# A change to a kernel

A Trainium2 kernel in raw Bass. Each change is traced through the code before it is run; then its result is given, and at the end why.

## The inputs

From the reference program:

~~~python
D_MODEL = 1024
BATCH = 1
SEQ = 512
DEPTH = 1
DEC_BATCH = 8
DEC_SEQ = 4
PAST_LEN = 256
PAGE_SIZE = 128
MIX_WIDTH = D_MODEL
ATTN_WIDTH = MIX_WIDTH // 2
SSM_WIDTH = MIX_WIDTH - ATTN_WIDTH
DIFF_HEAD_DIM = 64
N_DIFF_HEADS = ATTN_WIDTH // (2 * DIFF_HEAD_DIM)
SSM_GROUP = 16
N_SSM_GROUPS = SSM_WIDTH // SSM_GROUP
SSM_STATE = 64
N_MEM = 256
N_MEM_HEADS = 4
MEM_HEAD_DIM = D_MODEL // N_MEM_HEADS
D_FF = -(-8 * D_MODEL // (3 * 256)) * 256
IN_COLS = 3 * ATTN_WIDTH + SSM_WIDTH
Q_BLOCK = 128
RMS_EPS = 1e-6
DT_MIN = 1e-3
DT_MAX = 1e-1
kernel_name = "hybrid_diffattn_s5_memory_decoder_step"
~~~

The reference program's inputs, by name, type and shape:

~~~text
x_prompt: float32 [1, 512, 1024]
x_sample: float32 [8, 4, 1024]
mem_prompt: float32 [1, 256, 1024]
cache_k: float32 [1, 20, 128, 4, 128]
cache_v: float32 [1, 20, 128, 4, 128]
page_table: int32 [8, 2]
state_ssm_re: float32 [1, 8, 32, 64]
state_ssm_im: float32 [1, 8, 32, 64]
cache_mem_k: float32 [1, 8, 256, 4, 256]
cache_mem_v: float32 [1, 8, 256, 4, 256]
g_mix_pre: float32 [1, 1024]
g_mix_post: float32 [1, 1024]
w_in: float32 [1, 1024, 2048]
lam_q1: float32 [1, 64]
lam_k1: float32 [1, 64]
lam_q2: float32 [1, 64]
lam_k2: float32 [1, 64]
g_subln: float32 [1, 128]
ssm_lam_re: float32 [1, 32, 64]
ssm_lam_im: float32 [1, 32, 64]
ssm_log_dt: float32 [1, 32]
ssm_b_re: float32 [1, 32, 64, 16]
ssm_b_im: float32 [1, 32, 64, 16]
ssm_c_re: float32 [1, 32, 16, 64]
ssm_c_im: float32 [1, 32, 16, 64]
ssm_d: float32 [1, 32, 16]
w_glu: float32 [1, 512, 512]
g_ssm_out: float32 [1, 512]
w_out: float32 [1, 1024, 1024]
g_mem_pre: float32 [1, 1024]
g_mem_post: float32 [1, 1024]
g_mem_kv: float32 [1, 1024]
w_mq: float32 [1, 1024, 1024]
w_mk: float32 [1, 1024, 1024]
w_mv: float32 [1, 1024, 1024]
w_mo: float32 [1, 1024, 1024]
g_ffn_pre: float32 [1, 1024]
g_ffn_post: float32 [1, 1024]
w_gate: float32 [1, 1024, 2816]
w_up: float32 [1, 1024, 2816]
w_down: float32 [1, 2816, 1024]
~~~

## The kernel

This version passes the check below. Parts that the changes do not touch are left out, as marked.

~~~python
import math
import numpy as np
import concourse.bass as bass
from concourse import mybir
from concourse.alu_op_type import AluOpType as ALU
from contextlib import ExitStack
F32 = mybir.dt.float32
F32R = mybir.dt.float32r
I32 = mybir.dt.int32
ACT = mybir.ActivationFunctionType
AX_X = mybir.AxisListType.X
P = 128
D = 1024
KT = D // P
NP_TOK = 512
DB, DT = 8, 4
NS_TOK = DB * DT
TOK = NP_TOK + NS_TOK
HALF = TOK // 2
# ... lines 20 to 31 left out
EPS = 1e-6
LAM_INIT = 0.8 - 0.6 * math.exp(-0.3 * 0)
NEG = -1e30
Y_RSTD = 0
EPS_COL = 51
D_NM, D_L, D_R, D_MX = 52, 54, 56, 58
# ... lines 38 to 45 left out
RING = 8
GROUP = 4
# ... lines 48 to 65 left out
def build(nc, A, O):
# ... lines 67 to 72 left out
    S = sem
# ... lines 74 to 80 left out
    TOKB = TOK * 4
    Y0 = take(KT * TOKB)
    yT = at("yT", [P, KT, TOK], F32, Y0)
    W_RAW, W_HI, W_LO = take(16384), take(16384), take(16384)
# ... lines 85 to 90 left out
    TMP = take(4 * TOKB)
    sq = at("sq", [P, 2, TOK], F32, TMP)
    tt = at("tt", [P, 2, TOK], F32, TMP + 2 * TOKB)
# ... lines 94 to 96 left out
    RSTD = take(TOKB)
    rstd = at("rstd", [P, TOK], F32, RSTD)
    par = at("par", [P, N_PAR], F32, take(N_PAR * 4))
    small = at("small", [P, 64], F32, take(256))
# ... lines 101 to 107 left out
    x_hi = at("x_hi", [P, KT, TOK], F32R, B0)
    x_lo = at("x_lo", [P, KT, TOK], F32R, B0 + KT * TOKB)
# ... lines 110 to 121 left out
    sqacc_y = at("sqacc_y", [P, TOK], F32, B0 + 17408)
# ... lines 123 to 195 left out
    ring_hi = at("ring_hi", [P, RING, 512], F32R, W_HI)
    ring_lo = at("ring_lo", [P, RING, 512], F32R, W_LO)
    w_sum = at("w_sum", [P, 3, 512], F32, C0 + 87040)
    x_sum = at("x_sum", [P, 3, 2, 4, HALF], F32R, C0 + 60928)
    x_sum_f = at("x_sum_f", [P, 3, 2, 4, HALF], F32, C0 + 60928)
    x_sum4 = at("x_sum4", [P, 4, HALF], F32, C0 + 8192)
# ... lines 202 to 206 left out
    pall = ctx.enter_context(nc.psum_tensor("pall", [P, 8, 512], F32))
    def bank(i):
        return pall[:, i, :]
    def banks(i):
        return pall[:, i:i + 2, :].rearrange("p a b -> p (a b)")[:, 0:TOK]
    def halves(i):
        return pall[:, i:i + 2, 0:HALF]
# ... lines 214 to 223 left out
    def add_units(name, cols_list, kts=KT, cols=256, k_parts=1):
        first = len(units)
# ... lines 226 to 228 left out
        return first
# ... lines 230 to 236 left out
    U_FFN = len(units)
    assert U_FFN == 29
    PAIRS = DFF // 256
    DOWN_C = D // 256
    sev = []
    for first in range(0, PAIRS, GROUP):
        pairs = range(first, min(first + GROUP, PAIRS))
        sev += [(what, p, 4) for p in pairs if p for what in ("gate", "up")]
        sev += [("down", (first // GROUP, c), len(pairs)) for c in range(DOWN_C)]
    LAST_DOWN = (PAIRS - 1) // GROUP
    def sev_slot(n):
        return (U_FFN + n) % 2
# ... lines 249 to 255 stand in the diff
    G_CUT = (slice(0, 2), slice(2, 5), slice(5, 7))
    def quarters(n):
        np_ = sev[n][2]
        return w_raw[:, sev_slot(n), 0:2 * np_ * 256].rearrange("p (j k m c) -> p j k m c", k=2, m=2, c=P)
    def quarter(n, k, m):
        return quarters(n)[:, :, k, m, :]
    def w_part(t, n):
# ... lines 263 to 269 stand in the diff
        if what == "down":
            return z_down[:, 2 * at_[1], :], z_down[:, 2 * at_[1] + 1, :]
        if what == "up":
            return sq[:, 0, :], sq[:, 1, :]
        return gate_tile(at_, 0), gate_tile(at_, 1)
    def input_made(t):
        return x_sum_f[:, 2, 0] if t == 1 else x_sum_f[:, t, 1]
    def gate_tile(p, m):
        return gate_odd[m][:] if p % 2 else tt[:, m, :]
    H0, H1 = slice(0, HALF), slice(HALF, TOK)
# ... lines 280 to 285 left out
    J_MO = J_MQ + 8
    J_FFN = J_MO + 16
    assert J_FFN % 2 == 0
# ... lines 289 to 294 left out
    NORMS = [("ssmn", SF), ("n1", KT), ("n2", KT), ("n3", 2 * KT), ("n4", 2 * KT), ("n5", KT)]
    SPLIT, RESID, HALVED = ("ssmn", "n2", "n4"), ("n1", "n3"), ("n3", "n4")
    def counted(name, what, n):
        before = NORMS[:[x for x, _ in NORMS].index(name)]
        if name == "n3" and what in ("sq", "add"):
            return S("n3_" + what), n
        if what in ("sq", "add"):
            n += sum(t - (what == "add") * (2 if x in HALVED else 1) for x, t in before if x != "n3")
        elif what in ("hi", "lo"):
            n += sum(t for x, t in before if x in SPLIT)
        elif what in ("y", "r"):
            n += sum(t for x, t in before if x in RESID)
        else:
            n += sum(2 if x in HALVED else 1 for x, _ in before)
        return S("norm_" + what), n
    HALF_ORDER = [(4 * g + m, a) for g in range(2) for a in range(2) for m in range(4)]
    def in_half(a):
        return slice(a * HALF, (a + 1) * HALF)
# ... lines 313 to 380 left out
    w_hi_ready, w_lo_ready = S("w_hi_ready"), S("w_lo_ready")
    acc_full, acc_out = S("acc_full"), S("acc_out")
# ... lines 383 to 388 left out
    def _(sp_eng):
# ... lines 390 to 402 left out
        e.dma_start(xs_nat[0:NS_TOK, :], A["x_sample"].rearrange("b t d -> (b t) d")).then_inc(x_in, 16)
# ... lines 404 to 435 left out
        for kind, n in order:
# ... lines 437 to 442 left out
            elif kind == "m7":
                if n == 0:
                    ahead(U_GLU + 1)
                else:
                    e.wait_ge(acc_full, used(7))
# ... lines 448 to 455 left out
            elif kind == "ktr":
# ... lines 457 to 459 left out
                else:
                    e.dma_start(out_ks, k_tok[0:NS_TOK, 0, :]).then_inc(S(f"k_stored{n % 2}"), 16)
# ... lines 462 to 486 left out
            elif kind == "subln":
# ... lines 488 to 490 left out
                e.dma_start(x_res[0:NS_TOK, 4, :], A["x_sample"].rearrange("b t d -> (b t) d")).then_inc(x_in, 16)
# ... lines 492 to 496 left out
        e.wait_ge(acc_out, J_MQ)
# ... lines 498 to 501 left out
        e.wait_ge(acc_full, used(U_MQ - 1))
# ... lines 503 to 507 left out
        e.wait_ge(acc_full, used(U_MO - 1))
# ... lines 509 to 516 left out
        ahead(U_FFN - 3)
        gate = A["w_gate"][0].rearrange("(k p) c -> p k c", p=P)
        up = A["w_up"][0].rearrange("(k p) c -> p k c", p=P)
        e.wait_ge(S("dm_pv"), 2)
        for s_, w in enumerate((gate, up)):
            e.dma_start(wx_raw[:, s_, :].rearrange("p (k c) -> p k c", k=KT), w[:, :, 0:256]).then_inc(S("wx_in"), 16)
        ahead(U_FFN - 1)
# ... lines 524 to 530 stand in the diff
            else:
                src = (gate if what == "gate" else up)[:, :, at_ * 256:(at_ + 1) * 256]
            e.dma_start(w_raw[:, sev_slot(n), 0:2 * np_ * 256].rearrange("p (k c) -> p k c", k=2 * np_), src).then_inc(w_loaded[sev_slot(n)], 16)
            if n == 1:
                e.wait_ge(S("x_sum"), 4)
                e.dma_start(y_kept, yT[:]).then_inc(S("y_kept"), 16)
        e.wait_ge(S("y_kept"), 16)
        e.wait_ge(S("sev_p"), 7 * (len(sev) - DOWN_C))
        e.dma_start(y_back[:], y_kept).then_inc(S("y_kept"), 16)
        out_y = O["y_prompt"].rearrange("b (t p) d -> (b t) p d", p=P)
        for t in range(5):
# ... lines 542 to 544 left out
            else:
                store(O["y_sample"].rearrange("b t d -> (b t) d"), y_tok[0:NS_TOK, t, :])
# ... lines 547 to 551 left out
    def _(pool):
        e = pool
        def split_lo(n, kts, cols, i=None, per=0):
# ... lines 555 to 557 left out
            e.tensor_tensor(w_lo[:, n % 2, 0:w], w_raw[:, n % 2, 0:w], w_hi[:, n % 2, 0:w].bitcast(F32), ALU.subtract)\
                .then_inc(w_lo_ready, 1)
# ... lines 560 to 568 left out
        e.wait_ge(acc_out, 8)
# ... lines 570 to 575 left out
        for k in range(1, SF):
            e.wait_ge(*counted("ssmn", "sq", k + 1))
            if k == 1:
                e.tensor_tensor(sqacc[:], sq[:, 0, :], sq[:, 1, :], ALU.add).then_inc(S("norm_add"), 1)
            else:
                e.wait_ge(*counted("ssmn", "add", k - 1))
                e.tensor_tensor(sqacc[:], sqacc[:], sq[:, k % 2, :], ALU.add).then_inc(S("norm_add"), 1)
        e.wait_ge(w_lo_ready, U_OUT)
        for n in (U_OUT, U_OUT + 1):
            split_lo(n, *units[n][1:])
        for k in range(1, KT):
            e.wait_ge(*counted("n2", "sq", k + 1))
            if k == 1:
                e.tensor_tensor(sqacc[:], sq[:, 0, :], sq[:, 1, :], ALU.add).then_inc(S("norm_add"), 1)
            else:
                e.wait_ge(*counted("n2", "add", k - 1))
                e.tensor_tensor(sqacc[:], sqacc[:], sq[:, k % 2, :], ALU.add).then_inc(S("norm_add"), 1)
        e.wait_ge(w_lo_ready, U_MQ + 1)
        for n in range(U_MQ + 1, U_MO + 2):
            if n == U_MO:
                e.wait_ge(S("dm_pv"), 2)
            split_lo(n, *units[n][1:])
        def sev_lo(q):
            n, i = divmod(q, 7)
# ... lines 600 to 613 stand in the diff
        own = [0]
        def done(ins):
            own[0] += 1
            ins.then_inc(act_own, 1)
            e.wait_ge(act_own, own[0])
        def split_hi(n, kts, cols, i=None, per=0):
# ... lines 620 to 622 left out
            if n >= 2:
                e.wait_ge(acc_full, off * 2 + used(n - 2))
# ... lines 625 to 627 left out
        def hi_ahead(n):
            while todo[0] <= min(n, U_FFN - 1):
# ... lines 630 to 632 left out
        def square_glu(k):
# ... lines 634 to 636 left out
            e.activation(sq[:, k % 2, :], uT[:, k, :], ACT.Square, scale=0.5 * (SF * P) ** -0.5).then_inc(S("norm_sq"), 1)
        def gained(name, before, gbase, between=lambda k: None):
            for k in range(KT):
                if k:
                    between(k)
                e.wait_ge(*counted(before, "y", k + 1))
                e.activation(x_hi[:, k, :], yT[:, k, :], ACT.Copy, scale=par[:, gbase + k:gbase + k + 1]).then_inc(S("norm_hi"), 1)
                if k >= 2:
                    e.wait_ge(*(counted(name, "add", max(1, k - 2))))
                e.activation(sq[:, k % 2, :], yT[:, k, :], ACT.Square, scale=D ** -0.5).then_inc(S("norm_sq"), 1)
        def evac_squared(name, full, j, k, dst, gbase):
            e.wait_ge(acc_full, full)
            if k >= 2:
                e.wait_ge(*counted(name, "add", max(1, k - 2)))
            e.activation(two(sq[:, k % 2, :]), acc(j), ACT.Square, scale=D ** -0.5).then_inc(S("norm_sq"), 1)
            e.activation(two(dst), acc(j), ACT.Copy, scale=par[:, gbase + k:gbase + k + 1]).then_inc(acc_out, 1)
        def root(name):
# ... lines 654 to 656 left out
            e.activation(two(rstd[:]), halves(6), ACT.Sqrt, bias=small[:, EPS_COL:EPS_COL + 1]).then_inc(S("norm_root"), 1)
        def evac(j, dst, func=ACT.Copy, scale=1.0, n=HALF, full=None):
            e.wait_ge(acc_full, full or j + 1)
            src = acc(j) if n == HALF else bank(2 * (j % 2))[:, 0:n]
            e.activation(dst, src, func, scale=scale).then_inc(acc_out, 1)
# ... lines 662 to 695 left out
        e.activation(small[0:NS_TOK, 12:13], small[0:NS_TOK, 12:13], ACT.Sqrt).then_inc(S("x_root"), 1)
# ... lines 697 to 732 left out
        for kind, n in order:
# ... lines 734 to 797 left out
            elif kind == "exp":
# ... lines 799 to 801 left out
                for c in range(2):
                    ins = e.activation(a_s[:, n % 2, c, 0:nk], a_s[:, n % 2, c, 0:nk], ACT.Exp,
                                       bias=small[:, 28 + 2 * (n % 2) + c:29 + 2 * (n % 2) + c],
# ... lines 805 to 882 left out
        def memory_tokens(pr, t):
            e.wait_ge(acc_full, J_MK + 4 * pr + 2 + t + 1)
            e.activation((mk_tok if pr < 2 else mv_tok)[:, t, (pr % 2) * 512:(pr % 2 + 1) * 512], bank(2 * (pr % 2) + t), ACT.Copy)\
                .then_inc(acc_out, 1 if t else 3)
# ... lines 887 to 908 left out
        for kind, n in mem_order:
            if kind == "ma":
# ... lines 911 to 913 left out
                e.activation(m_p[:, n % 4, :], bank(4 + n % 2)[:, 0:NMEM], ACT.Exp, scale=MD ** -0.5,
                             bias=small[:, 28 + n % 4:29 + n % 4], accum_out=small[:, 32 + n % 4:33 + n % 4]).then_inc(S("att_exp"), 1)
# ... lines 916 to 924 left out
            elif kind == "dsm":
                e.wait_ge(S("ds_max"), 2 + 1)
                for t in range(2):
                    e.activation(dm_p[:, t, :], bank(3)[:, t * NMEM:(t + 1) * NMEM], ACT.Exp, scale=MD ** -0.5,
                                 bias=small[:, D_NM + t:D_NM + t + 1], accum_out=small[:, D_L + t:D_L + t + 1]).then_inc(S("ds_exp"), 1)
# ... lines 930 to 937 left out
        def evac_half(i):
            k, a = HALF_ORDER[i]
            e.wait_ge(acc_full, J_MO + i + 1)
            if i >= 4:
                e.wait_ge(*n3_add_after(i - 4))
            e.activation(q_half[:, i % 4, :], bank(i % 4)[:, 0:HALF], ACT.Square, scale=D ** -0.5).then_inc(S("n3_sq"), 1)
            e.activation(z_mo[:, k, in_half(a)], bank(i % 4)[:, 0:HALF], ACT.Copy, scale=par[:, G_MEM_POST + k:G_MEM_POST + k + 1]).then_inc(acc_out, 1)
        def root_half(name, src, a):
            e.wait_ge(*counted(name, "sum", a + 1))
            e.activation(columns(name, a), src[0:CHUNK, 300:304], ACT.Sqrt, bias=small[0:CHUNK, EPS_COL:EPS_COL + 1]).then_inc(S("norm_root"), 1)
        def rows_half(src, a):
            e.wait_ge(S("norm_rows"), 1 + 2 + a + 1)
            e.activation(rstd[:, in_half(a)], src[:, 0:HALF], ACT.Copy).then_inc(S("rstd_half"), 1)
# ... lines 951 to 953 left out
        def gained_half(a, k):
            e.wait_ge(*counted("n3", "y", 8 * a + k + 1))
            e.activation(x_hi[:, k, in_half(a)], yT[:, k, in_half(a)], ACT.Copy, scale=par[:, G_FFN_PRE + k:G_FFN_PRE + k + 1]).then_inc(S("norm_hi"), 1)
# ... lines 957 to 959 left out
            e.activation(q4_half[:, n % 4, :], yT[:, k, in_half(a)], ACT.Square, scale=D ** -0.5).then_inc(S("norm_sq"), 1)
        for i in range(13):
# ... lines 962 to 968 left out
            elif i == 11:
                e.activation(small[:, 60:61], small[:, EPS_COL:EPS_COL + 1], ACT.Sqrt)
# ... lines 971 to 985 left out
        def sev_hi(n, i):
            q = 7 * n + i
            if n == len(sev):
                return
            if q < RING:
                e.wait_ge(acc_full, J_FFN)
            else:
                e.wait_ge(S("sev_p"), q - RING + 1)
            if i in (1, 2, 4, 5):
                e.wait_ge(S("w_sum"), 4 * n + (None, 1, 3, None, 2, 4)[i])
            else:
                e.wait_ge(w_loaded[sev_slot(n)], 16 * ((U_FFN + n) // 2 + 1))
            e.activation(w_part(ring_hi[:, q % RING, :], n), sev_source(n, i), ACT.Copy).then_inc(S("sev_hi"), 1)
        def x_sum_hi(t):
            e.wait_ge(S("x_sum"), t + 1)
            if t == 3:
                e.wait_ge(acc_full, J_FFN + 8)
                e.activation(x_hi[:, 0:KT:2, H1], x_sum4[:], ACT.Copy).then_inc(S("x_sum_hi"), 1)
            else:
                if t == 2:
                    e.wait_ge(S("x_sum"), 4)
                    e.wait_ge(S("x_sum_lo"), 2)
                e.activation(x_sum[:, t, 0], input_made(t), ACT.Copy).then_inc(S("x_sum_hi"), 1)
        def sev_copy(n, i):
            what, at_, _ = sev[n]
            if what == "down" and at_[0]:
                return
            if i == 0:
                if what == "gate" and at_ > 1:
                    e.wait_ge(S("g_lo"), 3 * (at_ - 1))
                elif what == "up":
                    e.wait_ge(S("g_lo"), 3 * at_)
                elif what == "down" and at_[1] == 0:
                    e.wait_ge(S("y_kept"), 16)
            tiles, b = sev_tiles(n), sev_banks(n)
            e.wait_ge(S("sev_p"), 7 * n + i + 1)
# ... lines 1022 to 1028 stand in the diff
                e.wait_ge(S("sev_out"), 4 * sev.index(("gate", p, 4)) + 4)
            e.activation(gate_tile(p, m), gate_tile(p, m), ACT.Silu).then_inc(S("silu"), 1)
        def g_hi(p, i):
            e.wait_ge(S("g_made"), 3 * p + i + 1)
            at_ = G_CUT[i]
            e.activation(g_part[:, p % GROUP, at_, :], g_part_f[:, p % GROUP, 7 + at_.start:7 + at_.stop, :], ACT.Copy).then_inc(S("g_hi"), 1)
        def y_squares(n):
            c = sev[n][1][1]
            for m in range(2):
# ... lines 1038 to 1044 stand in the diff
                e.activation(zg[:, m, :], z_down[:, k, :], ACT.Copy, scale=par[:, G_FFN_POST + k:G_FFN_POST + k + 1]).then_inc(S("zg"), 1)
        for k in range(3):
            gained_half(1, k)
        root_half("n4", bank(6), 0)
        gained_half(1, 3)
# ... lines 1050 to 1052 left out
            gained_half(1, k)
        for i in range(3):
            sev_hi(0, i)
        root_half("n4", bank(7), 1)
        sev_hi(0, 3)
# ... lines 1058 to 1065 stand in the diff
        x_sum_hi(2)
        x_sum_hi(3)
        for n, (what, at_, np_) in enumerate(sev):
            before, p = sev[n - 1][:2] if n else ("none", 0)
            if before == "gate":
                silu(p, 0)
            elif before == "up":
                g_hi(p, 1)
            sev_copy(n, 0)
            sev_hi(n + 1, 0)
            if before == "gate":
                silu(p, 1)
            elif before == "up":
                g_hi(p, 2)
            sev_copy(n, 1)
            sev_hi(n + 1, 1)
# ... lines 1082 to 1098 stand in the diff
        own = [0]
        def done(ins):
            own[0] += 1
            ins.then_inc(dve_own, 1)
            e.wait_ge(dve_own, own[0])
        def mul(out, a, b):
            return e.tensor_tensor(out, a, b, ALU.mult)
        def add(out, a, b):
            return e.tensor_tensor(out, a, b, ALU.add)
        def sub(out, a, b):
            return e.tensor_tensor(out, a, b, ALU.subtract)
        def add_square(name, k):
            e.wait_ge(*counted(name, "sq", k + 1))
            if k == 1:
                add(sqacc[:], sq[:, 0, :], sq[:, 1, :]).then_inc(S("norm_add"), 1)
            else:
                e.wait_ge(*counted(name, "add", k - 1))
                add(sqacc[:], sqacc[:], sq[:, k % 2, :]).then_inc(S("norm_add"), 1)
# ... lines 1117 to 1119 left out
        def make_rstd(name):
            e.wait_ge(*counted(name, "root", 1))
            done(e.reciprocal(rstd[:], rstd[:]))
        def low_part(name, gbase, k):
            e.wait_ge(*counted(name, "hi", k + 1))
            e.scalar_tensor_tensor(out=x_lo[:, k, :], in0=yT[:, k, :], scalar=par[:, gbase + k:gbase + k + 1],
                                   in1=x_hi[:, k, :].bitcast(F32), op0=ALU.mult, op1=ALU.subtract).then_inc(S("norm_lo"), 1)
        lo_done = [0]
        def split_lo():
# ... lines 1129 to 1132 left out
            sub(w_lo[:, n % 2, 0:w], w_raw[:, n % 2, 0:w], w_hi[:, n % 2, 0:w].bitcast(F32)).then_inc(w_lo_ready, 1)
            lo_done[0] += 1
        e.memset(small[:, EPS_COL:EPS_COL + 1], EPS).then_inc(S("x_eps_ms"), 1)
# ... lines 1136 to 1142 left out
        e.tensor_scalar(small[:, 8:12], small[:, 0:4], 1.0 / D, EPS, ALU.mult, ALU.add).then_inc(S("x_eps_ms"), 1)
        e.tensor_scalar(small[0:NS_TOK, 12:13], small[0:NS_TOK, 4:5], 1.0 / D, EPS, ALU.mult, ALU.add).then_inc(S("x_eps_ms"), 1)
        e.wait_ge(S("x_root"), 1)
        e.reciprocal(small[:, 16:20], small[:, 8:12]).then_inc(S("x_rstd"), 1)
        e.reciprocal(small[0:NS_TOK, 20:21], small[0:NS_TOK, 12:13]).then_inc(S("x_rstd"), 1)
        e.wait_ge(S("x_rstd"), 2)
        e.wait_ge(S("x_ss"), 5)
        for t in XS_DVE:
            e.tensor_scalar(xs[:, t, :], x_nat[:, t, :], small[:, 16 + t:17 + t], None, ALU.mult).then_inc(S("xs_ready"), 1)
        e.wait_ge(S("par_full"), 1)
        done(e.tensor_copy(par[:], bank(0)[:, 0:N_PAR]))
        e.tensor_scalar(par[:, G_SSM:G_SSM + SF], par[:, G_SSM:G_SSM + SF], 0.5, None, ALU.mult).then_inc(S("par_ready"), 1)
# ... lines 1155 to 1184 left out
        def first_lo(half):
# ... lines 1186 to 1188 left out
            if half:
                ins.then_inc(w_lo_ready, 1)
        lo_done[0] = 1
        first_lo(0)
        for k in range(KT):
# ... lines 1194 to 1198 left out
            e.scalar_tensor_tensor(out=x_lo[:, k, :], in0=banks(X_BANKS[k]), scalar=par[:, G_MIX_PRE + k:G_MIX_PRE + k + 1],
                                   in1=x_hi[:, k, :].bitcast(F32), op0=ALU.mult, op1=ALU.subtract).then_inc(S("xs_lo"), 1)
# ... lines 1201 to 1205 left out
        def att_tail(n):
# ... lines 1207 to 1215 left out
            e.scalar_tensor_tensor(out=a_p[:, n % 2, 0:nk], in0=a_s[:, n % 2, 0, 0:nk], scalar=small[:, R + o:R + o + 1],
                                   in1=a_s[:, n % 2, 1, 0:nk], op0=ALU.mult, op1=ALU.add).then_inc(S("att_p"), 1)
        def ssm_low(k):
            e.wait_ge(*counted("ssmn", "hi", k + 1))
            e.scalar_tensor_tensor(out=ssm_lo[:, k, :], in0=uT[:, k, :], scalar=par[:, G_SSM + k:G_SSM + k + 1],
                                   in1=ssm_hi[:, k, :].bitcast(F32), op0=ALU.mult, op1=ALU.subtract).then_inc(S("norm_lo"), 1)
# ... lines 1222 to 1503 left out
        for k in range(KT):
            h = k // 2
            e.wait_ge(acc_full, J_MQ + k + 1)
            mul(two(qm[:, k, :]), acc(J_MQ + k), two(rstd[:])).then_inc(acc_out, 1)
            e.wait_ge(acc_out, J_MQ + k + 1)
            e.tensor_copy(dm_qz[:, :, k, 4 * h:4 * h + 4], qm[:, k, NP_TOK:TOK].rearrange("p (b t) -> p b t", t=DT)).then_inc(S("dmqz"), 1)
        def ma_tail(n):
# ... lines 1511 to 1513 left out
            e.tensor_scalar(m_p[:, o, :], m_p[:, o, :], small[:, R + o:R + o + 1], None, ALU.mult).then_inc(S("att_p"), 1)
        def ma_out(h):
            if h == 0:
                e.wait_ge(S("dmT_pe"), 32)
            for d in range(2):
# ... lines 1519 to 1521 left out
                sub(x_lo[:, 2 * h + d, 0:NP_TOK], bank(b), x_hi[:, 2 * h + d, 0:NP_TOK].bitcast(F32)).then_inc(S("ma_o"), 1)
        for kind, n in mem_order:
            if kind == "ma":
# ... lines 1525 to 1527 left out
                e.tensor_scalar(small[:, NM + o:NM + o + 1], small[:, MX + o:MX + o + 1], -MD ** -0.5, None, ALU.mult).then_inc(S("att_max"), 1)
# ... lines 1529 to 1534 left out
            elif kind == "dsm":
                e.wait_ge(S("dms"), 16)
                done(e.reduce_max(small[:, D_MX:D_MX + 2], bank(3).rearrange("p (t n) -> p t n", t=2), AX_X))
                e.tensor_scalar(small[:, D_NM:D_NM + 2], small[:, D_MX:D_MX + 2], -MD ** -0.5, None, ALU.mult).then_inc(S("ds_max"), 1)
            elif kind == "dsc":
                e.wait_ge(S("ds_exp"), 2 + 2)
                done(e.reciprocal(small[:, D_R:D_R + 2], small[:, D_L:D_L + 2]))
                for t in range(2):
                    e.tensor_scalar(dm_p[:, t, :], dm_p[:, t, :], small[:, D_R + t:D_R + t + 1], None, ALU.mult).then_inc(S("dp"), 1)
# ... lines 1544 to 1546 left out
            elif kind == "dot":
                t = n // 2
                e.wait_ge(S("dmoT"), n + 1)
                for h in (2 * (n % 2), 2 * (n % 2) + 1):
# ... lines 1551 to 1555 left out
                    sub(lo, src, hi.bitcast(F32)).then_inc(S("dmx"), 1)
        def split_lo_first(s_):
            e.wait_ge(S("wx_hi"), s_ + 1)
            sub(wx_lo[:, s_, :], wx_raw[:, s_, :], wx_hi[s_][:].bitcast(F32)).then_inc(S("wx_lo"), 1)
        def add_half(i):
            k, a = HALF_ORDER[i]
            e.wait_ge(*counted("n3", "sq", i + 1))
            if k == 1:
                add(sqacc[:, in_half(a)], q_half[:, (i - 1) % 4, :], q_half[:, i % 4, :]).then_inc(S("n3_add"), 1)
            elif k:
                if k > 4:
                    e.wait_ge(*counted("n3", "add", half_adds(i - 1)))
                else:
                    e.wait_ge(*counted("n3", "add", half_adds(HALF_ORDER.index((k - 1, a)))))
                add(sqacc[:, in_half(a)], sqacc[:, in_half(a)], q_half[:, i % 4, :]).then_inc(S("n3_add"), 1)
        def recip_half(name, a):
            e.wait_ge(*counted(name, "root", a + 1))
            e.reciprocal(columns(name, a), columns(name, a)).then_inc(S("norm_recip"), 1)
        def resid_half(a, k):
# ... lines 1575 to 1577 left out
            mul(t_half[:, n % 4, :], z_mo[:, k, in_half(a)], bank(4 + a)[:, 0:HALF]).then_inc(S("norm_r"), 1)
            e.wait_ge(*counted("n3", "r", n + 1))
            add(yT[:, k, in_half(a)], yT[:, k, in_half(a)], t_half[:, n % 4, :]).then_inc(S("norm_y"), 1)
        def low_half(a, k):
            n = 8 * a + k
            e.wait_ge(*counted("n4", "hi", n + 1))
            e.scalar_tensor_tensor(out=x_lo[:, k, in_half(a)], in0=yT[:, k, in_half(a)], scalar=par[:, G_FFN_PRE + k:G_FFN_PRE + k + 1],
                                   in1=x_hi[:, k, in_half(a)].bitcast(F32), op0=ALU.mult, op1=ALU.subtract).then_inc(S("norm_lo"), 1)
            e.wait_ge(*counted("n4", "sq", n + 1))
            if k == 1:
                add(sqacc[:, in_half(a)], q4_half[:, (n - 1) % 4, :], q4_half[:, n % 4, :]).then_inc(S("norm_add"), 1)
            elif k:
                e.wait_ge(*counted("n4", "add", 7 * a + k - 1))
                add(sqacc[:, in_half(a)], sqacc[:, in_half(a)], q4_half[:, n % 4, :]).then_inc(S("norm_add"), 1)
        lo_done[0] = U_MO + 2
        for i in range(12):
            add_half(i)
            if i == 5:
                e.wait_ge(w_lo_ready, U_MO + 2)
# ... lines 1597 to 1624 left out
        resid_half(1, 0)
        for k in range(1, KT):
            resid_half(1, k)
            low_half(1, k - 1)
            if k == 3:
# ... lines 1630 to 1656 stand in the diff
            gain = lambda k: par[:, G_FFN_PRE + k:G_FFN_PRE + k + 1]
            if t == 0:
                for j in range(4):
                    ins = e.tensor_scalar(t1[:, j, :], t1[:, j, :], gain(2 * j), None, ALU.mult)
            else:
                e.wait_ge(S("x_sum"), min(t, 2))
                for j in range(4):
                    k, a = ((1, 1), (0, 0), (1, 0))[t - 1]
                    ins = e.scalar_tensor_tensor(out=(t2, t3, x_sum4[:])[t - 1][:, j, :], in0=y[:, j, k, a, :], scalar=gain(2 * j + k),
                                                 in1=(t1, t2, t2)[t - 1][:, j, :], op0=ALU.mult, op1=ALU.subtract)
            ins.then_inc(S("x_sum"), 1)
# ... lines 1668 to 1676 stand in the diff
            sub(t3, b12, b22)
            done(sub(t1, b12, b11))
            done(sub(t2, b22, t1))
        def g_last(p):
            b21, t4, t2 = (g_part_f[:, p % GROUP, 7 + i, :] for i in (6, 5, 3))
            sub(t4, b21, t2).then_inc(S("g_made"), 1)
        def g_low(p, i):
            at_ = G_CUT[i]
            if i == 1:
                e.wait_ge(S("g_made"), 3 * p + 3)
            e.wait_ge(S("g_hi"), 3 * p + i + 1)
            sub(g_part[:, p % GROUP, 7 + at_.start:7 + at_.stop, :], g_part_f[:, p % GROUP, 7 + at_.start:7 + at_.stop, :],
# ... lines 1689 to 1700 stand in the diff
        def sev_evac(n):
            what, at_, _ = sev[n]
            u0, u1 = sev_tiles(n)
            A_, B_, C_ = sev_banks(n)
            out = S("sev_out")
            def ended(i):
                e.wait_ge(S("sev_p"), 7 * n + i + 1)
            if what == "up":
                p = at_
                g0, g1 = gate_tile(p, 0), gate_tile(p, 1)
                b11, b22, b21 = (g_part_f[:, p % GROUP, 7 + i, :] for i in (0, 1, 6))
# ... lines 1712 to 1714 left out
            add(u0[:, H0], u0[:, H0], B_).then_inc(out, 1)
            ended(4)
            add(u1[:, H1], u1[:, H1], A_).then_inc(out, 1)
            if what == "up":
                e.wait_ge(out, 4 * n + 1)
                mul(b11, u0[:, H0], g0[:, H0])
                e.wait_ge(out, 4 * n + 2)
                mul(b22, u1[:, H1], g1[:, H1]).then_inc(S("g_made"), 1)
# ... lines 1723 to 1728 stand in the diff
                e.wait_ge(out, 4 * n + 3)
                mul(u0, u0, rstd[:]).then_inc(S("gate_r"), 1)
                ended(6)
                mul(u1[:, H0], A_, rstd[:, H0]).then_inc(out, 1)
            elif what == "up":
                e.wait_ge(out, 4 * n + 3)
                done(mul(u0[:, H1], u0[:, H1], g0[:, H1]))
                g_sums(p)
                e.memset(small[:, 61:62], 0.0).then_inc(S("g_made"), 1)
                ended(6)
                mul(b21, A_, g1[:, H0]).then_inc(out, 1)
                e.wait_ge(out, 4 * n + 4)
                g_last(p)
            else:
                ended(6)
                if at_[0]:
                    add(u1[:, H0], u1[:, H0], A_).then_inc(out, 1)
                else:
                    e.tensor_copy(u1[:, H0], A_).then_inc(out, 1)
        def sev_add(n, i):
            b, tiles = sev_banks(n), sev_tiles(n)
            t = tiles[(0, 1, 0)[i]][:, (H0, H1, H1)[i]]
            e.wait_ge(S("sev_p"), 7 * n + i + 1)
# ... lines 1752 to 1783 stand in the diff
        for n, (what, at_, np_) in enumerate(sev):
            before, p = sev[n - 1][:2] if n else ("none", 0)
            adds = what == "down" and at_[0] > 0
# ... lines 1787 to 1792 stand in the diff
                g_low(p, 2)
            if adds:
                sev_add(n, 0)
            if n:
# ... lines 1797 to 1817 stand in the diff
        zg_out(KT - 1)
        e.wait_ge(*counted("n5", "root", 2))
        e.reciprocal(small[:, Y_RSTD:Y_RSTD + 4], small[:, Y_RSTD:Y_RSTD + 4])
        done(e.reciprocal(small[0:NS_TOK, Y_RSTD + 4:Y_RSTD + 5], small[0:NS_TOK, Y_RSTD + 4:Y_RSTD + 5]))
        e.wait_ge(S("zgT_out"), 2 * KT)
        for t in range(5):
            rows = P if t < 4 else NS_TOK
            e.wait_ge(S("yT_full"), t + 1)
            e.scalar_tensor_tensor(out=y_tok[0:rows, t, :], in0=y_tok[0:rows, t, :], scalar=small[0:rows, Y_RSTD + t:Y_RSTD + t + 1],
                                   in1=y_banks(t)[0:rows, :], op0=ALU.mult, op1=ALU.add).then_inc(S("y_ready"), 1)
    @block.tensor
    def _(pe):
# ... lines 1830 to 1835 left out
        def product(j, w_slot, cols, col, x_h, x_l, k_x, kts, first=True, last=True, k_off=0, ready=None):
            if first and j >= 2:
                e.wait_ge(acc_out, j - 1)
            for k in range(kts):
# ... lines 1840 to 1843 left out
                for w, x, s_, t_ in ((wh, x_h, True, False), (wh, x_l, False, False), (wl, x_h, False, True)):
                    for a in range(2):
                        ins = mm(acc(j)[:, a, :], w, x[:, k_x + k, a * HALF:(a + 1) * HALF],
                                 start=first and k == 0 and s_, stop=last and k == kts - 1 and t_)
            return ins
        def half_product(out, weights, m, a, at_k=None):
            for k in range(KT):
# ... lines 1851 to 1854 left out
                for w, x, s_, t_ in ((wh, x_hi, True, False), (wh, x_lo, False, False), (wl, x_hi, False, True)):
                    ins = mm(out[:, 0:HALF], w, x[:, k, in_half(a)], start=k == 0 and s_, stop=k == KT - 1 and t_)
            ins.then_inc(acc_full, 1)
        def unit(n, j, kts, cols, x_h, x_l, k_x=0, first=True, last=True, ready=None):
            e.wait_ge(w_lo_ready, n + 1)
            for m in range(cols // P):
                product(j + m, n % 2, cols, m * P, x_h, x_l, k_x, kts, first, last, ready=None if m else ready).then_inc(acc_full, 1)
# ... lines 1862 to 1890 left out
        def first_product(m, k):
            e.wait_ge(S("xs_lo"), k + 1)
            if k == 4:
                e.wait_ge(w_lo_ready, 1)
# ... lines 1895 to 1900 left out
        def first_unit():
# ... lines 1902 to 1907 left out
            for m in range(2):
                for k in (KT - 2, KT - 1):
                    ins = first_product(m, k)
                ins.then_inc(acc_full, 1)
        x_turn(0)
        x_turn(1)
        def s5_states(f):
            if f == 0:
                e.wait_ge(S("fir_out"), 1 + 4)
                e.wait_ge(acc_out, 4)
# ... lines 1918 to 2218 left out
        for kind, n in mem_order:
            if kind == "ma":
                h, i = MATT[n]
                e.wait_ge(acc_out, J_MQ + 2 * h + 2)
# ... lines 2223 to 2231 left out
            elif kind == "kt":
                t, k = n // KT, n % KT
                if k == 0:
                    e.wait_ge(S(f"kv_in{t}"), 64)
                    e.wait_ge(acc_out, J_MO)
# ... lines 2237 to 2291 left out
        for i, (k, a) in enumerate(HALF_ORDER):
            n = U_MO + k // 2
            e.wait_ge(w_lo_ready, n + 1)
            if i >= 4:
                e.wait_ge(acc_out, J_MO + i - 3)
# ... lines 2297 to 2314 left out
        for i in range(8):
            s_, a = i // 2 % 2, i // 4
            if i < 4:
                e.wait_ge(acc_out, J_MO + 12 + i + 1)
# ... lines 2319 to 2321 left out
        def zg_transposes(k):
# ... lines 2323 to 2327 left out
            e.transpose(bank(7)[0:NS_TOK, 0:P], zg[:, k % 2, NP_TOK:TOK], ident[:]).then_inc(S("zgT_full"), 1)
        def sev_input(n, i, j):
            what, at_, _ = sev[n]
            if what == "down":
                p = GROUP * at_[0] + j
                if at_[1] == 0:
# ... lines 2334 to 2340 stand in the diff
            k, half = {0: (0, H0), 3: (1, H0), 5: (1, H1), 6: (0, H1)}[i]
            return x_hi[:, 2 * j + k, half], x_lo[:, 2 * j + k, half]
        def seven(n):
            what, at_, np_ = sev[n]
            b = sev_banks(n)
# ... lines 2346 to 2357 stand in the diff
                    wh, wl = (r[:, q % RING, j * P:(j + 1) * P] for r in (ring_hi, ring_lo))
                    for w, x, s_, t_ in ((wh, xh, True, False), (wh, xl, False, False), (wl, xh, False, True)):
                        ins = mm(out, w, x, start=i in SEV_FIRST and j == 0 and s_, stop=j == np_ - 1 and t_,
                                 skip_group_check=i not in SEV_FIRST)
# ... lines 2362 to 2364 left out
        for n in range(len(sev)):
            seven(n)
        zg_transposes(KT - 2)
        def y_transposes(t):
            w = P if t < 4 else NS_TOK
            for k in range(KT):
                ins = e.transpose(y_banks(t)[0:w, k * P:(k + 1) * P], y_back[:, k, t * P:t * P + w], ident[:])
            ins.then_inc(S("yT_full"), 1)
# ... lines 2373 to 2379 stand in the diff
        ins.then_inc(S("norm_sum"), 1)
        e.wait_ge(S("sev_out"), 4 * len(sev))
        y_transposes(1)
        e.wait_ge(S("zgT_out"), 2 * KT)
# ... lines 2384 to 2394 left out
def kernel(**inputs):
# ... lines 2396 to 2399 left out
    for name, a in list(inputs.items()) + list(shape_tables().items()):
        a = np.ascontiguousarray(a)
        arrays[f"in_{name}"] = a
        A[name] = nc.dram_tensor(f"in_{name}", a.shape, mybir.dt.from_np(a.dtype), kind="ExternalInput").ap()
# ... lines 2404 to 2407 left out
~~~

## The check

Each version is built for the chip and then run in the instruction-level simulator with its race detector on. The run must end, and the outputs must be finite and agree with the reference within bounds. A version can fail by a data race, a semaphore race, a deadlock, NaN or inf, wrong values, a read of memory that it has not written, or a refusal by the build. The simulator fills memory that was never written with NaN and refuses most reads of bytes that still belong to an earlier tile. The race detector takes semaphore waits and drains, with what follows from them, as order. Queue order serves between TensorE's matmuls and transposes, except in the row-tile case below; on another engine it does not order a compute instruction's write after an earlier compute instruction's read, whatever the distance. It also counts as data races, when nothing orders them, two engines on one PSUM bank and 32-partition quadrant, reads included; two matmuls from different row tiles of one tiling mode into one bank and quadrant; and two Pool instructions in which different Q7 cores both read or both write the same 16 partitions, the cores being counted from each operand's start partition. A wait on an engine's compute instruction covers its earlier compute instructions. Most reads of SBUF or PSUM bytes last written under another tensor's name are refused, padding included.

## Change 1, to the kernel above

~~~diff
--- before.py
+++ after.py
@@ -249,7 +249,16 @@
     def group_end(d):
         return 1 + max(n for n, (what, at_, _) in enumerate(sev) if what == "down" and at_[0] == d)
     def sev_banks(n):
-        return [bank(3 * (n % 2) + i)[:, 0:HALF] for i in range(3)]
+        return [bank(i)[:, 0:HALF] for i in ((2, 3, 4) if n % 2 else (0, 1, 5))]
+    def sums_in_banks(n):
+        return 2 <= n < len(sev) - DOWN_C
+    def w_sums(n):
+        first = (bank(6), bank(7)) if sums_in_banks(n) else (w_sum[:, 0, :], w_sum[:, 1, :])
+        return [w_part(t, n) for t in (*first, w_sum[:, 2, :])]
+    def low_ready(n, i):
+        if i in (1, 2, 5):
+            return S("sum_lo"), 3 * n + (1, 2, 5).index(i) + 1
+        return S("sev_lo"), 4 * n + (0, 3, 4, 6).index(i) + 1
     SEV_BANK = (0, 2, 0, 1, 0, 2, 0)
     SEV_FIRST = (0, 1, 3)
     G_PLACE, G_BATCH = (0, 2, 3, 6, 4, 1, 5), (1, 2, 2, 3, 2, 1, 3)
@@ -263,7 +272,7 @@
         return t[:, 0:sev[n][2] * P].rearrange("p (j c) -> p j c", c=P)
     def sev_source(n, i):
         if i in (1, 2, 5):
-            return w_part(w_sum[:, (None, 0, 1, None, None, 2)[i], :], n)
+            return w_sums(n)[(1, 2, 5).index(i)]
         return quarter(n, *{0: (0, 0), 3: (1, 0), 4: (0, 1), 6: (1, 1)}[i])
     def sev_tiles(n):
         what, at_, _ = sev[n]
@@ -524,7 +533,9 @@
         down = A["w_down"][0].rearrange("(k p) c -> p k c", p=P)
         y_kept = y_keep.rearrange("p (k t) -> p k t", k=KT)
         for n, (what, at_, np_) in enumerate(sev):
-            e.wait_ge(*((S("sev_lo"), 7 * (n - 1)) if n >= 2 else (w_lo_ready, U_FFN - 1 + n)))
+            e.wait_ge(*((S("sev_lo"), 4 * (n - 1)) if n >= 2 else (w_lo_ready, U_FFN - 1 + n)))
+            if n >= 2:
+                e.wait_ge(S("w_sum"), 4 * (n - 1))
             if what == "down":
                 k0 = 2 * GROUP * at_[0]
                 src = down[:, k0:k0 + 2 * np_, at_[1] * 256:(at_[1] + 1) * 256]
@@ -600,14 +611,9 @@
             e.wait_ge(S("sev_hi"), q + 1)
             e.tensor_tensor(w_part(ring_lo[:, q % RING, :], n), sev_source(n, i), w_part(ring_hi[:, q % RING, :], n).bitcast(F32), ALU.subtract)\
                 .then_inc(S("sev_lo"), 1)
-        for q in range(7 * len(sev)):
-            if q in (3, 5):
-                t = (q - 3) // 2
-                e.wait_ge(S("x_sum_hi"), t + 1)
-                if t == 0:
-                    e.wait_ge(S("x_sum"), 2)
-                e.tensor_tensor(x_sum[:, t, 1], input_made(t), x_sum[:, t, 0].bitcast(F32), ALU.subtract).then_inc(S("x_sum_lo"), 1)
-            sev_lo(q)
+        for n in range(len(sev)):
+            for i in (0, 3, 4, 6):
+                sev_lo(7 * n + i)
     @block.scalar
     def _(act):
         e = act
@@ -1022,7 +1028,7 @@
             e.activation(tiles[(0, 1, 0)[i]][:, (H0, H1, H1)[i]], b[(0, 2, 0)[i]], ACT.Copy).then_inc(S("sev_copy"), 1)
         def silu(p, m):
             if p == 0:
-                e.wait_ge(acc_out, J_FFN + 5 + m)
+                e.wait_ge(acc_out, J_FFN + 3 + m)
             elif m == 0:
                 e.wait_ge(S("gate_r"), p)
             else:
@@ -1038,7 +1044,7 @@
                 k = 2 * c + m
                 e.wait_ge(S("sev_out"), 4 * n + 3 + m)
                 if k >= 2:
-                    e.wait_ge(*counted("n5", "add", max(1, k - 2)))
+                    e.wait_ge(*counted("n5", "add", k - 1))
                 e.activation(sq[:, m, :], z_down[:, k, :], ACT.Square, scale=D ** -0.5).then_inc(S("norm_sq"), 1)
                 if k >= 2:
                     e.wait_ge(S("zgT_full"), k - 1)
@@ -1058,8 +1064,8 @@
         sev_hi(0, 4)
         x_sum_hi(0)
         rows_half(bank(7), 1)
+        x_sum_hi(1)
         sev_hi(0, 5)
-        x_sum_hi(1)
         sev_hi(0, 6)
         for m in range(2):
             silu(0, m)
@@ -1082,17 +1088,17 @@
             sev_copy(n, 2)
             for i in range(2, 6):
                 sev_hi(n + 1, i)
-                if n == 0 and i < 5:
-                    g_hi(0, i - 2)
             if what == "up":
                 g_hi(at_, 0)
+            if n == 0:
+                for i in range(3):
+                    g_hi(0, i)
             sev_hi(n + 1, 6)
             if what == "down" and at_[0] == LAST_DOWN:
                 y_squares(n)
         e.wait_ge(*counted("n5", "sum", 1))
-        e.activation(small[:, Y_RSTD:Y_RSTD + 4], bank(4)[:, 0:4], ACT.Sqrt, bias=small[:, EPS_COL:EPS_COL + 1]).then_inc(S("norm_root"), 1)
-        e.activation(small[0:NS_TOK, Y_RSTD + 4:Y_RSTD + 5], bank(4)[0:NS_TOK, 4:5], ACT.Sqrt,
-                     bias=small[0:NS_TOK, EPS_COL:EPS_COL + 1]).then_inc(S("norm_root"), 1)
+        e.activation(small[:, Y_RSTD:Y_RSTD + 4], bank(4)[:, 0:4], ACT.Sqrt).then_inc(S("norm_root"), 1)
+        e.activation(small[0:NS_TOK, Y_RSTD + 4:Y_RSTD + 5], bank(4)[0:NS_TOK, 4:5], ACT.Sqrt).then_inc(S("norm_root"), 1)
     @block.vector
     def _(dve):
         e = dve
@@ -1630,27 +1636,36 @@
                 recip_half("n4", 0)
         low_half(1, KT - 1)
         def pair_half(i):
-            m, a, up = i % 2, i // 4, i // 2 % 2
+            m, a = i % 2, i // 4
             e.wait_ge(acc_full, J_FFN + i + 1)
-            mul((sq if up else tt)[:, m, in_half(a)], bank(i)[:, 0:HALF], rstd[:, in_half(a)]).then_inc(acc_out, 1)
+            mul(tt[:, m, in_half(a)], bank(i)[:, 0:HALF], rstd[:, in_half(a)]).then_inc(acc_out, 1)
         def weight_sums(n, which):
             if n == len(sev):
                 return
             a11, a12, a21, a22 = (quarter(n, k, m) for k, m in ((0, 0), (1, 0), (0, 1), (1, 1)))
-            s1, s2, s4 = (w_part(w_sum[:, i, :], n) for i in range(3))
+            s1, s2, s4 = w_sums(n)
             if 1 in which:
                 e.wait_ge(w_loaded[sev_slot(n)], 16 * ((U_FFN + n) // 2 + 1))
                 if n:
-                    e.wait_ge(S("sev_lo"), 7 * (n - 1) + 2)
+                    e.wait_ge(*low_ready(n - 1, 1))
+                if n == 2:
+                    e.wait_ge(acc_out, J_FFN + 8)
                 add(s1, a21, a22).then_inc(S("w_sum"), 1)
                 e.wait_ge(S("w_sum"), 4 * n + 1)
                 sub(a21, a21, a11).then_inc(S("w_sum"), 1)
             if 2 in which:
                 if n:
-                    e.wait_ge(S("sev_lo"), 7 * (n - 1) + 6)
+                    e.wait_ge(*low_ready(n - 1, 2))
+                    e.wait_ge(*low_ready(n - 1, 5))
                 sub(s2, s1, a11).then_inc(S("w_sum"), 1)
                 e.wait_ge(S("w_sum"), 4 * n + 3)
                 sub(s4, a12, s2).then_inc(S("w_sum"), 1)
+        def sum_low(n, i):
+            if n == len(sev):
+                return
+            q = 7 * n + i
+            e.wait_ge(S("sev_hi"), q + 1)
+            sub(w_part(ring_lo[:, q % RING, :], n), sev_source(n, i), w_part(ring_hi[:, q % RING, :], n).bitcast(F32)).then_inc(S("sum_lo"), 1)
         def input_sum(t):
             y = yT[:].rearrange("p (j k) (a t) -> p j k a t", k=2, a=2)
             t1, t2, t3 = (input_made(i) for i in range(3))
@@ -1668,9 +1683,11 @@
         def input_low(t):
             e.wait_ge(S("x_sum_hi"), t + 1)
             if t == 3:
-                sub(x_lo[:, 0:KT:2, H1], x_sum4[:], x_hi[:, 0:KT:2, H1].bitcast(F32)).then_inc(S("x_sum_dve"), 1)
+                sub(x_lo[:, 0:KT:2, H1], x_sum4[:], x_hi[:, 0:KT:2, H1].bitcast(F32)).then_inc(S("x_sum_lo"), 1)
             else:
-                sub(x_sum[:, t, 1], x_sum_f[:, t, 1], x_sum[:, t, 0].bitcast(F32)).then_inc(S("x_sum_dve"), 1)
+                if t == 0:
+                    e.wait_ge(S("x_sum"), 2)
+                sub(x_sum[:, t, 1], input_made(t), x_sum[:, t, 0].bitcast(F32)).then_inc(S("x_sum_lo"), 1)
         def g_sums(p):
             b11, b22, t1, t2, t3, t4, b21 = (g_part_f[:, p % GROUP, 7 + i, :] for i in range(7))
             b12 = sq[:, 0, H1]
@@ -1689,12 +1706,16 @@
                 g_part[:, p % GROUP, at_, :].bitcast(F32)).then_inc(S("g_lo"), 1)
         def first_pair():
             b11, b22, b21 = (g_part_f[:, 0, 7 + i, :] for i in (0, 1, 6))
-            e.wait_ge(S("x_sum_dve"), 2)
+            up = [bank(i)[:, 0:HALF] for i in (2, 3, 6, 7)]
+            e.wait_ge(S("x_sum_lo"), 4)
+            e.wait_ge(acc_full, J_FFN + 8)
             e.wait_ge(S("silu"), 2)
-            mul(b11, sq[:, 0, H0], tt[:, 0, H0])
-            mul(b22, sq[:, 1, H1], tt[:, 1, H1]).then_inc(S("g_made"), 1)
-            mul(b21, sq[:, 1, H0], tt[:, 1, H0])
-            done(mul(sq[:, 0, H1], sq[:, 0, H1], tt[:, 0, H1]))
+            mul(b11, up[0], tt[:, 0, H0]).then_inc(acc_out, 1)
+            mul(b21, up[1], tt[:, 1, H0]).then_inc(acc_out, 1)
+            mul(sq[:, 0, H1], up[2], tt[:, 0, H1]).then_inc(acc_out, 1)
+            mul(b22, up[3], tt[:, 1, H1]).then_inc(acc_out, 1)
+            e.wait_ge(acc_out, J_FFN + 8)
+            e.memset(small[:, 61:62], 0.0).then_inc(S("g_made"), 1)
             g_sums(0)
             e.memset(small[:, 61:62], 0.0).then_inc(S("g_made"), 1)
             g_last(0)
@@ -1723,6 +1744,8 @@
             elif what == "gate":
                 e.wait_ge(out, 4 * n + 2)
                 mul(u1[:, H1], u1[:, H1], rstd[:, H1])
+            if n:
+                sum_low(n + 1, 5)
             ended(5)
             add(u0[:, H1], u0[:, H1], C_).then_inc(out, 1)
             if what == "gate":
@@ -1752,32 +1775,33 @@
             add(t, t, b[(0, 2, 0)[i]]).then_inc(S("sev_copy"), 1)
         def y_square(k):
             e.wait_ge(*counted("n5", "sq", k + 1))
-            if k == 1:
-                add(sqacc_y[:], sq[:, 0, :], sq[:, 1, :]).then_inc(S("norm_add"), 1)
-            elif k:
-                e.wait_ge(*counted("n5", "add", k - 1))
-                add(sqacc_y[:], sqacc_y[:], sq[:, k % 2, :]).then_inc(S("norm_add"), 1)
+            if k:
+                e.wait_ge(*counted("n5", "add", k))
+            add(sqacc_y[:], sqacc_y[:], sq[:, k % 2, :]).then_inc(S("norm_add"), 1)
         def zg_out(k):
             e.wait_ge(S("zgT_full"), k + 1)
             e.tensor_copy(y_tok[:, 0:4, k * P:(k + 1) * P], bank(6).rearrange("p (t c) -> p t c", t=4)).then_inc(S("zgT_out"), 1)
             e.tensor_copy(y_tok[0:NS_TOK, 4, k * P:(k + 1) * P], bank(7)[0:NS_TOK, 0:P]).then_inc(S("zgT_out"), 1)
         e.wait_ge(S("rstd_half"), 1)
-        for i in range(4):
-            pair_half(i)
+        pair_half(0)
+        pair_half(1)
         weight_sums(0, (1, 2))
         y_even = yT[:].rearrange("p (j k) (a t) -> p j k a t", k=2, a=2)
         done(sub(x_sum_f[:, 0, 1], y_even[:, :, 0, 1, :], y_even[:, :, 0, 0, :]))
         recip_half("n4", 1)
         input_sum(0)
         input_sum(1)
+        input_low(0)
         e.wait_ge(S("rstd_half"), 2)
         pair_half(4)
         pair_half(5)
         input_sum(2)
-        pair_half(6)
+        input_low(1)
         input_sum(3)
-        pair_half(7)
+        sum_low(0, 1)
+        sum_low(0, 2)
         input_low(2)
+        sum_low(0, 5)
         weight_sums(1, (1, 2))
         input_low(3)
         first_pair()
@@ -1787,6 +1811,9 @@
             if before == "up":
                 g_low(p, 0)
                 g_low(p, 1)
+            if n == 1:
+                for i in range(3):
+                    g_low(0, i)
             if n:
                 weight_sums(n + 1, (1,))
             if before == "up":
@@ -1797,21 +1824,23 @@
                 weight_sums(n + 1, (2,))
             if adds:
                 sev_add(n, 1)
+            sum_low(n + 1, 1)
+            if adds:
                 sev_add(n, 2)
-            if before == "gate":
-                for m in range(2):
-                    e.wait_ge(S("silu"), 2 * p + m + 1)
-                    mul(gate_tile(p, m), gate_tile(p, m), rstd[:])
-            if n == 0:
-                for i in range(3):
-                    g_low(0, i)
+            sum_low(n + 1, 2)
             last = what == "down" and at_[0] == LAST_DOWN
-            if last and at_[1]:
+            if last and at_[1] == 0:
+                done(mul(sqacc_y[:], rstd[:], rstd[:]))
+                done(e.reciprocal(sqacc_y[:], sqacc_y[:]))
+                done(e.tensor_scalar(sqacc_y[:], sqacc_y[:], EPS / P, None, ALU.mult))
+            elif last:
                 y_square(2 * at_[1] - 2)
                 y_square(2 * at_[1] - 1)
                 zg_out(2 * at_[1] - 2)
                 zg_out(2 * at_[1] - 1)
             sev_evac(n)
+            if n == 0:
+                sum_low(1, 5)
         y_square(KT - 2)
         y_square(KT - 1)
         zg_out(KT - 2)
@@ -2334,7 +2363,7 @@
                     e.wait_ge(S("g_lo"), 3 * p + G_BATCH[i])
                 return g_part[:, p % GROUP, G_PLACE[i], :], g_part[:, p % GROUP, 7 + G_PLACE[i], :]
             if n == 0 and j == 0 and i in (1, 2, 4, 6):
-                e.wait_ge(*{1: (S("x_sum_lo"), 1), 2: (S("x_sum_lo"), 2), 4: (S("x_sum_dve"), 1), 6: (S("x_sum_dve"), 2)}[i])
+                e.wait_ge(S("x_sum_lo"), {1: 1, 2: 2, 4: 3, 6: 4}[i])
             if i in (1, 2, 4):
                 t = (None, 0, 1, None, 2)[i]
                 return x_sum[:, t, 0, j, :], x_sum[:, t, 1, j, :]
@@ -2346,12 +2375,12 @@
             for i in range(7):
                 q = 7 * n + i
                 if i == 0:
-                    e.wait_ge(*((S("sev_out"), 4 * (n - 1)) if n >= 2 else (acc_out, J_FFN + 3 * (n + 1))))
+                    e.wait_ge(*((S("sev_out"), 4 * (n - 1)) if n >= 2 else (acc_out, J_FFN + (6 if n else 4))))
                 elif i in (2, 4):
                     e.wait_ge(S("sev_copy"), 3 * n + i - 1)
                 elif i == 6:
                     e.wait_ge(S("sev_out"), 4 * n + 2)
-                e.wait_ge(S("sev_lo"), q + 1)
+                e.wait_ge(*low_ready(n, i))
                 out = b[SEV_BANK[i]]
                 for j in range(np_):
                     xh, xl = sev_input(n, i, j)
@@ -2373,7 +2402,7 @@
         e.wait_ge(S("y_kept"), 32)
         y_transposes(0)
         zg_transposes(KT - 1)
-        e.wait_ge(*counted("n5", "add", KT - 1))
+        e.wait_ge(*counted("n5", "add", KT))
         for t in range(5):
             w = P if t < 4 else NS_TOK
             ins = mm(bank(4)[0:w, t:t + 1], sqacc_y[:, t * P:t * P + w], ones[:, 0:1], start=True, stop=True)
~~~

### Trace

1. Hunks in order.
- `sev_banks`: banks 0,1,5 for even n and 2,3,4 for odd n. `w_sums` puts s1, s2 in banks 6, 7 for 2 <= n < len(sev)-4. `low_ready` splits the count into `sum_lo` (i 1,2,5) and `sev_lo` (i 0,3,4,6).
- `sev_source` reads `w_sums`.
- SP weight load: waits on `sev_lo` 4(n-1) and `w_sum` 4(n-1).
- Pool: only i 0,3,4,6. Its `x_sum_lo` block and waits are removed.
- ACT: `silu(0,m)` wait J_FFN+3+m; `y_squares` add wait k-1; `x_sum_hi(1)` and `g_hi(0,i)` moved; final Sqrt without bias.
- DVE: `pair_half` gate only; new `weight_sums` waits; new `sum_low`; `input_low` counts on `x_sum_lo`; `first_pair` reads banks 2,3,6,7; `y_square` always accumulates; `sqacc_y` seeded; the gate-times-`rstd` block removed.
- PE: `x_sum_lo` waits, first-bank waits, `low_ready`, n5 add KT.

2. Constants. D_FF = ceil(8192/768)*256 = 2816, PAIRS = 11, DOWN_C = 4, LAST_DOWN = 2. sev: n0 gate1, n1 up1, n2 gate2, n3 up2, n4 gate3, n5 up3, n6..9 down0, then 8+4, then 6+4; len = 32. Banks 6, 7 hold sums for n = 2..27.

3. `acc_out` after J_FFN, all on DVE: pair_half 0, 1, 4, 5 give +1..+4; `first_pair` reads banks 2, 3, 6, 7 and gives +5..+8. `silu(0,m)` waits +3+m, which is pair_half(4+m), and that covers the earlier DVE write of H0. PE seven(0) waits +4: banks 0, 1, 5 are read by pair_half 0, 1, 5. seven(1) waits +6: banks 2, 3 are read at +5, +6 and bank 4 at +3. Both bank sets are free in time.

4. Operand legality in banks 6, 7. `add(s1,...)` writes fp32 to PSUM, and `sub(s2, s1, a11)`, `sub(s4, a12, s2)` and `sum_low` each have one PSUM input. Pool takes only quarters for i 0,3,4,6, so it touches no PSUM. Width is at most 4*128 = 512 fp32, one bank.

5. Which quarters does Pool read? The printed `sev_source` returns a sum for (1,2,5), and quarter (0,1) for i=4. That is a21, rewritten in place by `sub(a21, a21, a11)`. The printed `sev_hi` waits `if i in (1, 2, 4, 5)` on `w_sum` 4n+(1,3,2,4) for i = 1,2,4,5. So hi(n,1) waits only 4n+1.

6. Bank 6, ACT against DVE, n = 2. DVE order in loop trip n=1: `weight_sums(2,(1,))`: `add(s1)` makes `w_sum` 9, `sub(a21)` makes 10; then `g_low(p,2)` is skipped since before is gate; then `weight_sums(2,(2,))`: waits `low_ready(1,2)` and `low_ready(1,5)`, then `sub(s2, s1, a11)` reads bank 6. ACT `sev_hi(2,1)` waits `sev_p` 15-8+1 = 8 and `w_sum` 9, then reads bank 6, all 128 partitions. Are these two reads ordered?

7. DVE read before ACT read? ACT's waits ahead of hi(2,1) in its trip n=1: silu(1,0) on `gate_r` 1 (sev_evac(0)); `sev_copy(1,0)` on `g_lo` 3 (the three `g_low(0,i)`, which precede `weight_sums(2,(1,))`) and `sev_p` 8; hi(2,0) on `w_loaded`; silu(1,1) on `sev_out` 4; `sev_copy(1,1)` on `sev_p` 9; hi(2,1) on `w_sum` 9. `sev_p` 9 is PE product (1,1), which waits `sev_copy` only at i 2, 4, and `low_ready(1,1)` = `sum_lo` 4, made in DVE trip 0. None of these DVE instructions lies at or after `sub(s2, s1, a11)`, which is `w_sum` 11.

8. ACT read before DVE read? DVE's waits ahead of `sub(s2,...)`: `sum_lo` 5 and 6, own instructions, which waited `sev_hi` 10 and 13, that is hi(1,2) and hi(1,5). `g_low(0,i)` waits `g_hi` up to 3, issued in ACT trip 0. `w_loaded` for n=2 follows SP waits `sev_lo` 4 and `w_sum` 4, which reach hi(0,6). hi(2,1) raises `sev_hi` to 16; DVE first waits on 16 in `sum_low(2,1)`, which stands after `weight_sums(2,(2,))`. No chain orders the ACT read first.

9. So for n = 2, ScalarE and VectorE read bank 6 on the same quadrants with no order. The Trainium skill, page "PSUM — Partial Sum Buffer", states that two different engines on one bank and quadrant collide, a read against a read included. The check counts this as a data race. With s1 in SBUF `w_sum` the two reads were harmless; in the bank they are not.

10. Bank 7 for n = 2. `sub(s2,...)` writes it (11), `sub(s4, a12, s2)` reads it (12). hi(2,2) waits `w_sum` 4n+3 = 11 only, and `sev_p` 9. Between hi(2,1) and hi(2,2) stands `sev_copy(1,2)`, waiting `sev_p` 10; PE (1,2) waits `sev_copy` 4 and `sum_lo` 5. Nothing reaches `w_sum` 12, so hi(2,2) and `sub(s4,...)` form a second unordered pair. The same pattern recurs for middle trips such as n = 10 and up to n = 27.

11. Is a deadlock met earlier? DVE prologue: `input_low(0)` waits `x_sum_hi` 1, which needs `x_sum` 1 and ACT's earlier hi(0,0..4) on `acc_full` J_FFN and `w_sum` up to 3; `weight_sums(0)` precedes it. `rstd_half` 2 comes from `rows_half` after x_sum_hi(0). `input_low(1)` needs x_sum_hi(1), now before hi(0,5). `sum_low(0,5)` needs `sev_hi` 6, issued before x_sum_hi(2). `weight_sums(1)` waits `sum_lo` 1, 2, 3, all made. x_sum_hi(2) waits `x_sum_lo` 2, made by input_low(1). The prologue completes.

12. Trip 0. ACT hi(1,0), q=7, waits `acc_full`; hi(1,1) waits `sev_p` 1. hi(1,2..5) wait `sev_p` 2..5; PE (0,2), (0,4) need `sev_copy` 1, 3, issued earlier on ACT. DVE `sum_low(1,1)`, `(1,2)` wait `sev_hi` 9, 10, then `sev_evac(0)`, `sum_low(1,5)` on 13. `g_hi(0,i)` waits `g_made` from `first_pair`. No cycle, so trip 1 is reached.

13. `sum_lo` order: 1,2,5 for n=0; (1,1),(1,2),(1,5) in trip 0; later (n+1,1),(n+1,2), then (n+1,5) in `sev_evac`. It matches `low_ready`. The ring slot write in `sum_low` follows `sev_hi`, which waited `sev_p`.

14. SP load for n waits `sev_lo` 4(n-1), Pool's last of unit n-2, which covers hi(n-2,6), and `w_sum` 4(n-1), DVE's last read of that slot. Closed by those two waits.

15. n5 counts: eight adds now, `y_square(k)` waits add k, PE waits KT; ACT waits k-1 before reusing `sq[:, m]`, the add of k-2. Consistent. The rescaled epsilon and dropped `rstd` factor lie at the end of the run; the width of the `ones` sum is in lines left out.

16. Weighing. The unordered ACT and DVE reads of bank 6 at n = 2 follow from the printed waits and do not depend on timing, since no wait links them. Bank 7 gives a second instance in the same trip. No build refusal or deadlock was found before them, and any value error would show only at the end. The forecast is a PSUM bank conflict reported as a data race.

Verdict before the run: it fails with a data race (chance of passing: 6 in 100).

### Result

The version failed with a data race.

~~~text
PsumBankConflict: PSUM bank conflict (core 0): Activation READ(pall) and the earlier DVE READ(pall) both use PSUM bank 6, partitions 0-31, and nothing orders them: the earlier instruction is DVE instruction #806 and engine Activation is only synchronized with DVE instructions through #804.
Prior Instruction I-4365 : DVE TensorTensor wait:S[sum_lo]>=6 out=[dt.float32@pall_set+3584:[[4096, 128], [1, 512]]] in=[dt.float32@pall_set+3072:[[4096, 128], [1, 512]], dt.float32@w_raw_50_set+2048:[[4096, 128], [512, 4], [1, 128]]] op=AluOpType.subtract  update:S[w_sum]++1
Current Instruction I-2017 : ACT Activation wait:S[w_sum]>=9 out=[dt.float32r@ring_hi_170_set+3584:[[4096, 128], [1, 512]]] in=[dt.float32@pall_set+3072:[[4096, 128], [1, 512]], 0, 1, 0] func=ActivationFunctionType.Copy  update:S[sev_hi]++1
~~~

## Trying a fix

Steps 6 to 9 found this fault: ScalarE's `sev_hi(2, 1)`, released at `w_sum` 9, reads bank 6 beside DVE #806, `sub(s2, s1, a11)`, whose increment is 11; the wait covers DVE only through #804. Step 10 gives bank 7's twin, which needs 12.

~~~diff
--- before.py
+++ after.py
@@ -999,5 +999,5 @@
                 e.wait_ge(S("sev_p"), q - RING + 1)
             if i in (1, 2, 4, 5):
-                e.wait_ge(S("w_sum"), 4 * n + (None, 1, 3, None, 2, 4)[i])
+                e.wait_ge(S("w_sum"), 4 * n + (None, 3, 4, None, 2, 4)[i])
             else:
                 e.wait_ge(w_loaded[sev_slot(n)], 16 * ((U_FFN + n) // 2 + 1))
~~~

ScalarE reads bank 6 after `sub(s2, ...)` and bank 7 after `sub(s4, ...)`; `sum_low` already follows each ScalarE read through `sev_hi`. The later waits could deadlock, but `weight_sums(n + 1, (2,))` needs only low parts from the previous trip and `g_hi(p, 2)`, which precedes `sev_hi(n + 1, 1)`. The main risk left is a fault in the later rescaling or transposes, hidden so far. Chance of passing: 77 in 100.

The patched version passed the check.

The pass, in the simulator and not on a chip, shows that the two new waits together are enough; neither was run alone. They cure the fault but add more order than needed: for n = 0, 1 and 28 to 31 the sums lie in SBUF, and ScalarE's freedom to read them earlier is given up. "needs only low parts" is false: ahead of it in the queue `weight_sums(n + 1, (1,))` also waits for `w_loaded`, and, where it runs, `sev_add(n, 0)` for `sev_p`. Neither of these waits needs `sev_hi(n + 1, 1)`, so they close no cycle.

## Why change 1 failed

The rule is the bank and quadrant one of the Trainium skill, page "PSUM — Partial Sum Buffer": reads by two engines must be ordered too. Before the change the same wait was enough, because s1 and s2 lay in SBUF `w_sum`.

On a chip the two reads collide when they overlap in time: the page reports status 1004 and mostly wrong data for colliding readers. This kernel on a chip: not run.

The trace in hindsight. Steps 6 to 9 decided it. Step 10's bank 7 pair is not reported; the patched version's wait of 4n+4 orders it.

Step 15 is false where it puts the dropped `rstd` factor at the end of the run: the removed block stood in the trip after every gate, from n = 1 on, and the first pair loses the factor in `pair_half` and `first_pair`; only the rescaled epsilon comes late, at n = 28. Step 4 is too broad in giving every `sum_low` one PSUM input, since with i = 5 it reads `w_sum` in SBUF and has none. Neither slip touches the verdict.

Step 15 rested on left-out lines for the `ones` sum, and steps 7, 10 and 12 on `sev_p` counting once per product. The patched version's pass is consistent with both, and finds no deadlock and no value out of bounds, for the simulator only.

To carry over. When a buffer read by both ScalarE and VectorE moves from SBUF into a PSUM bank, check that waits order every access of one engine to that bank and quadrant against every access of the other, in either direction and reads included, and not only each read after the write that produced the data.
